# A change to a kernel

A Trainium2 kernel in Tile. Each change is traced through the code before it is run; then its result is given, and at the end why.

## The inputs

From the reference program:

~~~python
D_MODEL = 1024
BATCH = 1
SEQ = 1024
DEPTH = 1
D_MIX = D_MODEL
ATTN_HEADS = 8
ATTN_KV_HEADS = 2
ATTN_HEAD_DIM = 64
ATTN_GROUP = ATTN_HEADS // ATTN_KV_HEADS
WINDOW = 128
BLOCK = 128
N_BUCKETS = 32
MAX_DISTANCE = 128
GDN_HEADS = 4
GDN_HEAD_DIM = 128
CONV_K = 5
CHUNK = 64
N_DIR = 2
D_FF = 4 * D_MODEL
EPS = 1e-6
ATTN_Q = ATTN_HEADS * ATTN_HEAD_DIM
ATTN_KV = ATTN_KV_HEADS * ATTN_HEAD_DIM
GDN_W = GDN_HEADS * GDN_HEAD_DIM
D_IN = ATTN_Q + 2 * ATTN_KV + 4 * GDN_W + 2 * N_DIR * GDN_HEADS
SPLIT_POINTS = (ATTN_Q,
                ATTN_Q + ATTN_KV,
                ATTN_Q + 2 * ATTN_KV,
                ATTN_Q + 2 * ATTN_KV + 3 * GDN_W,
                ATTN_Q + 2 * ATTN_KV + 4 * GDN_W,
                ATTN_Q + 2 * ATTN_KV + 4 * GDN_W + N_DIR * GDN_HEADS)
kernel_name = "hymba_swa_gdn_relu2_encoder"
_drawn_inputs = setup_inputs
def setup_inputs(seed: int = 0) -> dict:
    key = jax.random.key(seed)
    ks = jax.random.split(key, 16)
    nrm = lambda k, shape, scale: jax.random.normal(k, shape, dtype=jnp.float32) * scale
    gain = lambda k, shape: 1.0 + 0.02 * jax.random.normal(k, shape, dtype=jnp.float32)
    dt = jnp.exp(jax.random.uniform(ks[7], (DEPTH, N_DIR, GDN_HEADS), minval=math.log(1e-3), maxval=math.log(1e-1)))
    return {
        "x": nrm(ks[0], (BATCH, SEQ, D_MODEL), 1.0),
        "norm_mix_w": gain(ks[1], (DEPTH, D_MODEL)),
        "w_in": nrm(ks[2], (DEPTH, D_MODEL, D_IN), D_MODEL ** -0.5),
        "rel_bias": nrm(ks[3], (N_BUCKETS, ATTN_HEADS), 0.5),
        "attn_sink": nrm(ks[4], (DEPTH, ATTN_HEADS), 1.0),
        "conv_w": nrm(ks[5], (DEPTH, CONV_K, 3 * GDN_W), CONV_K ** -0.5),
        "gdn_a_log": jnp.log(jax.random.uniform(ks[6], (DEPTH, N_DIR, GDN_HEADS), minval=1.0, maxval=16.0)),
        "gdn_dt_bias": dt + jnp.log(-jnp.expm1(-dt)),
        "gdn_norm_w": gain(ks[8], (DEPTH, GDN_HEAD_DIM)),
        "w_out": nrm(ks[9], (DEPTH, D_MIX, D_MODEL), D_MIX ** -0.5),
        "norm_ffn_w": gain(ks[10], (DEPTH, D_MODEL)),
        "w_ffn_in": nrm(ks[11], (DEPTH, D_MODEL, D_FF), D_MODEL ** -0.5),
        "w_ffn_out": nrm(ks[12], (DEPTH, D_FF, D_MODEL), D_FF ** -0.5),
        "norm_final_w": gain(ks[13], (D_MODEL,)),
    }
def setup_inputs(seed=0):
    import zlib
    import numpy as np
    out = dict(_drawn_inputs(seed))
    spreads = {}
    factors = {'norm_mix_w': 3.943,
     'attn_sink': 64.0,
     'gdn_norm_w': 6.504,
     'norm_ffn_w': 11.493,
     'norm_final_w': 20.031,
     'rel_bias': 3.047}
    for name, (base, spread) in spreads.items():
        noise = np.random.default_rng([zlib.crc32(name.encode()), seed]).standard_normal(out[name].shape)
        drawn = base * np.exp(spread * noise) if base else spread * noise
        out[name] = __import__('jax').numpy.asarray(drawn.astype(out[name].dtype))
    for name, factor in factors.items():
        out[name] = (out[name] * factor).astype(out[name].dtype)
    return out
~~~

## The kernel

This version passes the check below. Parts that the changes do not touch are left out, as marked.

~~~python
import itertools
import numpy as np
import concourse.bass as bass
import concourse.tile as tile
from concourse import mybir
from concourse.masks import make_identity
F32 = mybir.dt.float32
F32R = mybir.dt.float32r
BF16 = mybir.dt.bfloat16
AF = mybir.ActivationFunctionType
ALU = mybir.AluOpType
AX = mybir.AxisListType
P = 128
SEQ = 1024
D = 1024
NT = SEQ // P
NK = D // P
HALF = 512
GH = 4
DFF = 4096
EPS = 1e-6
WINDOW = 128
NBUCKETS = 32
MAXDIST = 128
NEG = -1e30
C_AQ, C_AK, C_AV = 0, 512, 640
C_GQ, C_GK, C_GV, C_Z, C_AB = 768, 1280, 1792, 2304, 2816
SECOND = ("P1", "P2", "P6", "P5", "P7", "P3", "P4")
SECOND_RIGHT = {"P1": "B11", "P2": "B21", "P6": "T2", "P5": "T1", "P7": "T3", "P3": "B22", "P4": "N4"}
def bucket_onehot():
# ... lines 31 to 42 left out
    return out
def weave(*streams):
    live = [[0.0, i, g, w] for i, (g, w) in enumerate(streams)]
    while live:
        s = min(live, key=lambda e: (e[0], e[1]))
        try:
            v = next(s[2])
            s[0] += v / s[3]
            yield v
        except StopIteration:
            live.remove(s)
def run(gen):
    for _ in gen:
        pass
def chain(*gens):
    for g in gens:
        yield from g
class Block:
    def __init__(self, tc, io):
        self.tc, self.nc, self.io = tc, tc.nc, io
        self.n = 0
    def name(self, tag):
        self.n += 1
        return f"{tag}_{self.n}"
    def buf(self, tag, bufs, shape, dt=F32):
        return self.pool.tile(list(shape), dt, name=self.name(tag), tag=tag, bufs=bufs)
    def pg(self, shape=(P, SEQ), dt=F32):
        return self.buf("pg", 28, shape, dt)
    def sc(self, shape=(P, SEQ), dt=F32):
        return self.buf("sc", 4, shape, dt)
    def wr(self, shape=(P, 4, 256), dt=F32):
        return self.buf("wr", 4, shape, dt)
    def wh(self, shape=(P, SEQ), dt=F32R):
        return self.buf("wh", 3, shape, dt)
    def wl(self, shape=(P, SEQ), dt=F32R):
        return self.buf("wl", 3, shape, dt)
    def pt(self, shape=(P, HALF), dt=F32):
        return self.buf("pt", 12, shape, dt)
    def small(self, shape, bufs=12, tag="sm", dt=F32):
        return self.few.tile(list(shape), dt, name=self.name(tag), tag=tag, bufs=bufs)
    def ps(self, tag, shape=(P, HALF)):
        return self.psum.tile(list(shape), F32, name=self.name(tag), tag=tag, bufs=4)
    def split(self, raw, h, l, eng=None):
        nc = self.nc
        nc.scalar.copy(out=h, in_=raw)
        (eng or nc.gpsimd).tensor_tensor(out=l, in0=raw, in1=h.bitcast(F32), op=ALU.subtract)
    def mm3(self, ps, wh, wl, xh, xl, first, last, onto=False):
        nc = self.nc
        nc.tensor.matmul(ps, wh, xh, start=first, stop=False, skip_group_check=onto)
        nc.tensor.matmul(ps, wh, xl, start=False, stop=False, skip_group_check=onto)
        nc.tensor.matmul(ps, wl, xh, start=False, stop=last, skip_group_check=onto)
    def setup(self):
        nc, io, c = self.nc, self.io, self.const
        t = lambda name, shape, dt=F32: c.tile(list(shape), dt, name=name)
# ... lines 97 to 104 left out
        nc.gpsimd.memset(self.nhalf_exp, -0.5)
        rows = self.sc((77, P))
        for r, src in ((0, io["conv_w"].rearrange("o k (c p) -> (o k c) p", p=P)),
                       (60, io["norm_mix_w"].rearrange("o (k p) -> (o k) p", p=P)),
                       (68, io["norm_ffn_w"].rearrange("o (k p) -> (o k) p", p=P)), (76, io["gdn_norm_w"])):
            nc.scalar.dma_start(out=rows[r:r + src.shape[0], :], in_=src)
        ps = self.ps("psB", (P, 77))
# ... lines 112 to 116 left out
    def setup2(self):
        nc, io, c = self.nc, self.io, self.const
        t = lambda name, shape, dt=F32: c.tile(list(shape), dt, name=name)
# ... lines 120 to 122 left out
        self.tri = []
        for d, (cm, step) in enumerate(((-1, 1), (1, -1))):
            u = t(f"tri{d}", (P, P))
            nc.gpsimd.affine_select(out=u, in_=ones, pattern=[[step, P]], compare_op=ALU.is_ge, fill=0.0,
                                    base=0, channel_multiplier=cm)
            self.tri.append(u)
        self.identb = t("identb", (P, P), BF16)
        nc.gpsimd.tensor_copy(out=self.identb, in_=self.ident)
        self.maskb = []
        for d in range(2):
            m = t(f"maskb{d}", (P, P), BF16)
            nc.gpsimd.tensor_scalar(out=m, in0=self.tri[d], scalar1=-1.0, scalar2=-NEG, op0=ALU.add, op1=ALU.mult)
            self.maskb.append(m)
        self.selb, self.zero = t("selb", (P, 16), BF16), t("zero", (P, 1))
        nc.gpsimd.memset(self.zero, 0.0)
# ... lines 138 to 146 left out
        self.ssk, self.irk, self.rk2 = (self.head.tile([P, GH, NT], F32, name=n) for n in ("ssk", "irk", "rk2"))
        self.ssq = t("ssq", (P, GH, NT))
    def rstd(self, ss, out):
        nc = self.nc
        nc.gpsimd.tensor_scalar(out=ss, in0=ss, scalar1=1.0 / D, scalar2=EPS, op0=ALU.mult, op1=ALU.add)
        nc.gpsimd.tensor_tensor(out=out, in0=ss, in1=self.nhalf_exp[:, :1], op=ALU.pow)
    def load_x(self, t):
        x = self.pg((P, D))
        self.nc.sync.dma_start(out=x, in_=self.io["x"][0, t * P:(t + 1) * P, :])
        return x
    def norm_rows(self, x, dst=None):
        nc = self.nc
        ss, rs = self.small((P, 1)), self.small((P, 1))
        xs = dst if dst is not None else x
        scr = self.pt((P, D), BF16)
        nc.scalar.activation(out=scr, in_=x, func=AF.Square, accum_out=ss)
        self.rstd(ss, rs)
        nc.vector.tensor_scalar(out=xs, in0=x, scalar1=rs, scalar2=None, op0=ALU.mult)
        return xs
    def transpose_row(self, row, i, ps, k):
        self.nc.tensor.transpose(ps[:, i * P:(i + 1) * P], row[:, k * P:(k + 1) * P], self.ident)
    def split_rows(self, ps, w, k, out):
        nc = self.nc
        t = self.pg((P, 2, HALF), F32R)
        nc.scalar.activation(out=t[:, 0], in_=ps, func=AF.Copy, scale=w[:, k:k + 1])
        nc.vector.scalar_tensor_tensor(out=t[:, 1], in0=ps, scalar=w[:, k:k + 1], in1=t[:, 0].bitcast(F32),
                                       op0=ALU.mult, op1=ALU.subtract)
        out.append(t)
    def transpose_split(self, rows, w, pstag, out):
        for k in range(NK):
            ps = self.ps(pstag)
            for i in range(4):
                self.transpose_row(rows[i], i, ps, k)
            self.split_rows(ps, w, k, out)
            yield 0.5
    def transpose_first(self, rows, w, out):
        ps = [self.ps("psA" if k < 4 else "psB") for k in range(NK)]
        for i in range(4):
            for k in range(NK):
                self.transpose_row(rows[i], i, ps[k], k)
        for k in range(NK):
            self.split_rows(ps[k], w, k, out)
    def load_w(self, srcs):
        raws = []
        for kh in range(2):
            raw = self.wr()
            for sl, ap in srcs(kh):
                self.nc.sync.dma_start(out=raw[:, :, sl], in_=ap)
            raws.append(raw)
        return raws
    def w_cols(self, w, c0, n):
        return lambda kh: [(slice(0, n), w[kh * 512:(kh + 1) * 512, c0:c0 + n].rearrange("(k p) c -> p k c", p=P))]
    def split_w(self, raws, view):
        h, l = self.wh((P, NK, P)), self.wl((P, NK, P))
        for kh in range(2):
            self.split(view(raws[kh]), h[:, 4 * kh:4 * kh + 4, :], l[:, 4 * kh:4 * kh + 4, :])
        return h, l
    def gemm(self, ws, xs, pstag):
        ps = self.ps(pstag)
        for k in range(NK):
            self.mm3(ps, ws[0][:, k, :], ws[1][:, k, :], xs[k][:, 0], xs[k][:, 1], k == 0, k == NK - 1)
        return ps
    def pair(self, raws, order=None):
        ws = []
        for half in range(2):
            for i in range(2):
                if half == 0:
                    ws.append(self.split_w(raws, lambda r: r[:, :, i * P:(i + 1) * P]))
                yield i, half, self.gemm(ws[i], self.xt[half], "psA")
    def load_ab(self):
        raw = self.wr((P, NK, 16))
        self.nc.sync.dma_start(out=raw, in_=self.io["w_in"][0, :, C_AB:C_AB + 16].rearrange("(k p) c -> p k c", p=P))
        return raw
    def proj_ab(self, raw):
        nc = self.nc
        wt = self.wh((P, 2, NK, 32))
        whl, whz = wt[:, 0], wt[:, 1]
        nc.scalar.copy(out=whl[:, :, 0:16], in_=raw)
        nc.gpsimd.tensor_tensor(out=whl[:, :, 16:32], in0=raw, in1=whl[:, :, 0:16].bitcast(F32), op=ALU.subtract)
        nc.vector.tensor_copy(out=whz[:, :, 0:16], in_=whl[:, :, 0:16].bitcast(F32))
        zero = self.small((P, NK * 16), bufs=1, tag="zab")
        nc.gpsimd.memset(zero, 0.0)
        nc.vector.tensor_copy(out=whz[:, :, 16:32], in_=zero.rearrange("p (k c) -> p k c", k=NK))
        ab = self.sc((32, SEQ))
        for half in range(2):
            ps = self.ps("psA")
            for k in range(NK):
                x = self.xt[half][k]
                nc.tensor.matmul(ps[:32, :], whl[:, k, :], x[:, 0], start=k == 0, stop=False)
                nc.tensor.matmul(ps[:32, :], whz[:, k, :], x[:, 1], start=False, stop=k == NK - 1)
            nc.vector.tensor_copy(out=ab[:, half * HALF:(half + 1) * HALF], in_=ps[:32, :])
            yield
        ps = self.ps("psB", (P, NT, 32))
# ... lines 240 to 245 left out
    def gates(self, ps):
        nc = self.nc
        c = self.const
        mk = lambda name: c.tile([P, NT, 8], F32, name=name)
        tmp = lambda: self.small((P, NT, 8), bufs=6, tag="gt")
        vt = nc.vector
        bc = lambda a: a.unsqueeze(1).to_broadcast([P, NT, 8])
        u, nb = tmp(), tmp()
        vt.tensor_tensor(out=u, in0=ps[:, :, 0:8], in1=bc(self.dtb), op=ALU.add)
# ... lines 255 to 277 left out
        for d in range(2):
            sl = slice(4 * d, 4 * d + 4)
            nc.tensor.matmul(gps[:, 0, :, sl], self.tri[d], g[:, :, sl], start=True, stop=True)
        nc.tensor.matmul(gps[:, 1], self.ones, g, start=True, stop=True)
        gc2 = self.small((P, NT, 8), bufs=1, tag="gc2")
        self.ngc, self.egc, self.negc, self.egl, self.ew = (mk(n) for n in ("ngc", "egc", "negc", "egl", "ew"))
# ... lines 284 to 287 left out
        nc.scalar.activation(out=self.egl, in_=gps[:, 1], func=AF.Exp)
        vt.tensor_tensor(out=self.ew, in0=gps[:, 1], in1=gc2, op=ALU.subtract)
        nc.scalar.activation(out=self.ew, in_=self.ew, func=AF.Exp)
        tp = self.ps("psB", (64, P))
        nc.tensor.transpose(tp, gc2.rearrange("p c x -> p (c x)"), self.ident)
        rr = self.sc((64, 2, P))
        part = self.small((64, 3, P), bufs=1, tag="gparts", dt=BF16)
        nc.scalar.copy(out=part[:, 0, :], in_=tp)
        vt.tensor_copy(out=rr[:, 0, :], in_=part[:, 0, :])
        vt.tensor_tensor(out=rr[:, 1, :], in0=tp, in1=rr[:, 0, :], op=ALU.subtract)
        vt.tensor_copy(out=part[:, 1, :], in_=rr[:, 1, :])
        vt.tensor_copy(out=rr[:, 0, :], in_=part[:, 1, :])
        vt.tensor_tensor(out=part[:, 2, :], in0=rr[:, 1, :], in1=rr[:, 0, :], op=ALU.subtract)
        self.grow = c.tile([P, GH, P], BF16, name="grow")
# ... lines 302 to 306 left out
    def conv_silu(self, ct, raw, out):
        nc = self.nc
        acc = self.sc((P, SEQ)) if out is None else out
        w = self.conv[:, ct, :]
        nc.vector.tensor_scalar(out=acc, in0=raw[:, 2:2 + SEQ], scalar1=w[:, 2:3], scalar2=None, op0=ALU.mult)
        for j in (0, 1, 3, 4):
            nc.vector.scalar_tensor_tensor(out=acc, in0=raw[:, j:j + SEQ], scalar=w[:, j:j + 1], in1=acc,
                                           op0=ALU.mult, op1=ALU.add)
        nc.scalar.activation(out=acc, in_=acc, func=AF.Silu)
        return acc
    def proj_conv(self, c0, kind, raws=None):
        nc = self.nc
        for p in range(2):
            if raws is None:
                raws = self.load_w(self.w_cols(self.io["w_in"][0], c0 + 256 * p, 256))
            bufs = []
            for i, half, ps in self.pair(raws):
                if half == 0:
                    raw = self.sc((P, SEQ + P))
                    nc.gpsimd.memset(raw[:, 0:2], 0.0)
                    nc.gpsimd.memset(raw[:, SEQ + 2:SEQ + 4], 0.0)
                    bufs.append(raw)
                raw = bufs[i]
                nc.scalar.copy(out=raw[:, 2 + half * HALF:2 + (half + 1) * HALF], in_=ps)
                yield 5.2
                if half == 1:
                    h = 2 * p + i
                    ct = {"q": 0, "k": 4, "v": 8}[kind] + h
                    out = None if kind == "v" else self.pg()
                    out = self.conv_silu(ct, raw, out)
                    getattr(self, "head_" + kind)(h, out)
            raws = None
    def transposed(self, src, half, tag="psB"):
        nc = self.nc
        ps = self.ps(tag, (P, 4, P))
        for i in range(4):
            o = half * HALF + i * P
            nc.tensor.transpose(ps[:, i, :], src[:, o:o + P], self.ident)
        return ps
    def sumsq(self, ps, dst):
        scr = self.small((P, P), bufs=2, tag="scr")
        for i in range(4):
            self.nc.scalar.activation(out=scr, in_=ps[:, i, :], func=AF.Square, accum_out=dst[:, i:i + 1])
# ... lines 350 to 353 left out
        for half in range(2):
# ... lines 355 to 367 left out
    def head_q(self, h, out):
        self.qT[h] = out
        self.nc.sync.dma_start(out=self.qtd[h], in_=out)
        for half in range(2):
            ps = self.transposed(out, half)
            self.sumsq(ps, self.ssq[:, h, 4 * half:4 * half + 4])
    def head_v(self, h, out):
        nc = self.nc
        for half in range(2):
            ps = self.transposed(out, half)
            v = self.pt((P, 4, P))
            sl = slice(4 * half, 4 * half + 4)
            nc.vector.tensor_tensor(out=v, in0=ps, in1=self.irk[:, h, sl].unsqueeze(2).to_broadcast([P, 4, P]), op=ALU.mult)
            nc.sync.dma_start(out=self.kvd[sl, :, 1, h, :].rearrange("c t d -> t c d"), in_=v)
    def proj_z(self):
        nc = self.nc
        for p in range(2):
            raws = self.load_w(self.w_cols(self.io["w_in"][0], C_Z + 256 * p, 256))
            for i, half, ps in self.pair(raws):
                z = self.pt()
                nc.scalar.activation(out=z, in_=ps, func=AF.Silu)
                nc.sync.dma_start(out=self.zd[2 * p + i, :, half * HALF:(half + 1) * HALF], in_=z)
                yield 5.2
    def proj_attn(self):
        nc = self.nc
        w = self.io["w_in"][0]
        raws = self.load_w(self.w_cols(w, C_AK, 256))
        lo, up = slice(0, 64), slice(64, 128)
        self.kh, self.kl = [self.pg(dt=F32R) for _ in range(2)], [self.pg(dt=F32R) for _ in range(2)]
        for v, o in enumerate((up, lo)):
            nc.vector.tensor_copy(out=self.kl[v][o, :], in_=self.zero[o, :].to_broadcast([64, SEQ]))
        self.va = self.pg((P, NT, P))
        for i, half, ps in self.pair(raws):
            tok = slice(half * HALF, (half + 1) * HALF)
            t = self.pt()
            nc.vector.tensor_copy(out=t, in_=ps)
            if i == 0:
                swap = self.pt()
                nc.sync.dma_start(out=swap[up, :], in_=t[lo, :])
                nc.sync.dma_start(out=swap[lo, :], in_=t[up, :])
                for v, (r, o) in enumerate(((lo, up), (up, lo))):
                    nc.scalar.copy(out=self.kh[v][r, tok], in_=t[r, :])
                    nc.scalar.copy(out=self.kh[v][o, tok], in_=swap[o, :])
                    nc.gpsimd.tensor_tensor(out=self.kl[v][r, tok], in0=t[r, :], in1=self.kh[v][r, tok].bitcast(F32),
                                            op=ALU.subtract)
            else:
                pv = self.transposed(t, 0)
                nc.vector.tensor_copy(out=self.va[:, 4 * half:4 * half + 4, :], in_=pv)
            yield 5.2
        for kv in range(2):
            raws = self.load_w(self.w_cols(w, C_AQ + 256 * kv, 256))
            for i, half, ps in self.pair(raws):
                q, qh = self.pt(), self.pt(dt=F32R)
                nc.vector.tensor_scalar(out=q, in0=ps, scalar1=0.125, scalar2=None, op0=ALU.mult)
                nc.scalar.copy(out=qh, in_=q)
                nc.gpsimd.tensor_tensor(out=q, in0=q, in1=qh.bitcast(F32), op=ALU.subtract)
                for part, t in enumerate((qh.bitcast(F32), q)):
                    o = 64 * (kv ^ part)
                    for g in range(2):
                        nc.sync.dma_start(out=self.qad[kv, 2 * i + g, o:o + 64, half * HALF:(half + 1) * HALF],
                                          in_=t[64 * g:64 * g + 64, :])
                if i == 1 and half == 0:
                    self.qs.append(self.query(0, kv))
                yield 5.2
    def bias_rows(self):
        nc = self.nc
        rb = self.small((NBUCKETS + 1, 8), bufs=1, tag="rb")
        nc.gpsimd.memset(rb[NBUCKETS:NBUCKETS + 1, :], 1.0)
        nc.sync.dma_start(out=rb[0:NBUCKETS, :], in_=self.io["rel_bias"])
        oh = self.pt((NBUCKETS + 1, 512))
        nc.sync.dma_start(out=oh, in_=self.io["onehot"])
        ps = self.ps("psB")
        nc.tensor.matmul(ps[:8, :], rb, oh, start=True, stop=True)
        row = self.pt((8, 512))
        nc.vector.tensor_copy(out=row, in_=ps[:8, :])
        nc.sync.dma_start(out=self.biasd, in_=row.unsqueeze(1).to_broadcast([8, 32, 512]))
    def bias_table(self):
        self.bias = []
        for b in range(4):
            t = self.pg((P, 2, 3 * P))
            for m in range(4):
                src = bass.AP(tensor=self.biasd.tensor,
                              offset=self.biasd.offset + 2 * b * 32 * 512 + P - 1 - 32 * m,
                              ap=[[511, 32], [32 * 512, 2], [1, 3 * P]])
                self.nc.sync.dma_start(out=t[32 * m:32 * m + 32], in_=src)
            self.bias.append(t)
    def attn_scores(self, n, kv, mx, q, mk):
        nc = self.nc
        lo, hi = max(n - 1, 0), min(n + 2, NT)
        width, boff = (hi - lo) * P, (lo - (n - 1)) * P
        tiles = []
        for gp in range(2):
            s = mk((P, 2, 3 * P))
            for i in range(2):
                g = 2 * gp + i
                head = 4 * kv + g
                ps = self.ps("psA")
                keys = slice(lo * P, hi * P)
                nc.tensor.matmul(ps[:, :width], q[:, g, :], self.kh[kv][:, keys], start=True, stop=False)
                nc.tensor.matmul(ps[:, :width], q[:, g, :], self.kl[kv][:, keys], start=False, stop=True)
                nc.vector.tensor_tensor_reduce(out=s[:, i, :width], in0=ps[:, :width],
                                               in1=self.bias[head // 2][:, head % 2, boff:boff + width],
                                               op0=ALU.add, op1=ALU.max, scale=1.0, scalar=-3e38,
                                               accum_out=mx[:, g:g + 1])
            tiles.append(s)
        nm, es, sm = (self.small((P, 4), tag="nm", bufs=12) for _ in range(3))
        ns = self.nsink[:, 4 * kv:4 * kv + 4]
        nc.vector.scalar_tensor_tensor(out=nm, in0=mx, scalar=-1.0, in1=ns, op0=ALU.mult, op1=ALU.min)
        nc.vector.tensor_tensor(out=es, in0=nm, in1=ns, op=ALU.subtract)
        nc.scalar.activation(out=es, in_=es, func=AF.Exp)
        for g in range(4):
            s = tiles[g // 2][:, g % 2, :width]
            nc.scalar.activation(out=s, in_=s, func=AF.Exp, bias=nm[:, g:g + 1], accum_out=sm[:, g:g + 1])
        nc.vector.tensor_tensor(out=sm, in0=sm, in1=es, op=ALU.add)
        nc.vector.reciprocal(out=sm, in_=sm)
        for g in range(4):
            s = tiles[g // 2][:, g % 2, :width]
            (nc.gpsimd if g == 3 else nc.vector).tensor_scalar(out=s, in0=s, scalar1=sm[:, g:g + 1], scalar2=None,
                                                               op0=ALU.mult)
        return tiles, list(range(lo, hi))
    def attn_transpose(self, tiles, kbs):
        nc = self.nc
        out = []
        for j in range(len(kbs)):
            ps = self.ps("psA", (P, 4, P))
            for g in range(4):
                nc.tensor.transpose(ps[:, g, :], tiles[g // 2][:, g % 2, j * P:(j + 1) * P], self.ident)
            pt = self.pt((P, 4, P))
            nc.scalar.copy(out=pt, in_=ps)
            out.append(pt)
        return out
    def attn_value(self, n, pts, kbs):
        nc = self.nc
        ps = self.ps("psA")
        last = len(kbs) - 1
        for j in range(last, -1, -1):
            for kv in (1, 0):
                nc.tensor.matmul(ps[64 * kv:64 * kv + 64, :], self.va[:, kbs[j], 64 * kv:64 * kv + 64],
                                 pts[kv][j].rearrange("p g q -> p (g q)"), start=j == last, stop=j == 0)
        o = self.pt()
        nc.vector.tensor_copy(out=o, in_=ps)
        nc.sync.dma_start(out=self.mad[n], in_=o)
    def query(self, n, kv):
        q = self.pt((P, 4, P), F32R)
        self.nc.gpsimd.dma_start(out=q, in_=self.qad[kv, :, :, n * P:(n + 1) * P].rearrange("g c t -> c g t").bitcast(F32R))
        return q
    def attention(self):
        steps = [(n, kv) for n in range(NT) for kv in range(2)]
        qs = self.qs
        open_, pts = [], []
        def close():
            n, kv, tiles, kbs = open_.pop(0)
            pts.append(self.attn_transpose(tiles, kbs))
            yield 1.3
            if kv == 1:
                self.attn_value(n, pts[:], kbs)
                pts.clear()
                yield 2.6
        for i, (n, kv) in enumerate(steps):
            mk = self.pg if i % 3 == 2 else self.wr
            open_.append((n, kv, *self.attn_scores(n, kv, self.small((P, 4), tag="nm", bufs=12), qs.pop(0), mk)))
            if i + 2 < len(steps):
                qs.append(self.query(*steps[i + 2]))
            yield 1.3
            if len(open_) > 2:
                yield from close()
        while open_:
            yield from close()
    def prep(self):
        nc = self.nc
        self.diag = [self.pg((P, 32, 32)) for _ in range(2)]
        for c in range(NT):
            sl = slice(c * P, (c + 1) * P)
            gg, kq = self.ps("psB", (P, GH, P)), self.ps("psB", (P, GH, P))
            for h in range(GH):
                nc.tensor.matmul(gg[:, h, :], self.kT[h][:, sl], self.kT[h][:, sl], start=True, stop=True)
            for h in range(GH):
                nc.tensor.matmul(kq[:, h, :], self.kT[h][:, sl], self.qT[h][:, sl], start=True, stop=True)
            for d in range(2):
                dec, at = self.pt((P, GH, P)), self.pt((P, GH, P))
                rows = self.ps("psB", (P, GH, P))
                i = 2 * c + d
                nc.tensor.matmul(rows, self.selb[:, i:i + 1].to_broadcast([P, P]), self.grow, start=True, stop=False)
                nc.tensor.matmul(rows, self.identb, self.maskb[d].unsqueeze(1).to_broadcast([P, GH, P]),
                                 start=False, stop=True)
                for h in range(GH):
                    i = 4 * d + h
                    nc.scalar.activation(out=dec[:, h, :], in_=rows[:, h, :], func=AF.Exp,
                                         bias=self.ngc[:, c, i:i + 1])
                for h in range(GH):
                    i = 4 * d + h
                    nc.vector.scalar_tensor_tensor(out=at[:, h, :], in0=dec[:, h, :],
                                                   scalar=self.cc[:, c, i:i + 1], in1=gg[:, h, :],
                                                   op0=ALU.mult, op1=ALU.mult)
                for q in range(4):
                    r = slice(32 * q, 32 * q + 32)
                    nc.scalar.copy(out=self.diag[d][r, :, 4 * c:4 * c + 4].rearrange("p i h -> p h i"),
                                   in_=at[r, :, r])
                nc.sync.dma_start(out=self.atd[c, :, d], in_=at)
                nc.vector.tensor_tensor(out=dec, in0=dec, in1=kq, op=ALU.mult)
                nc.sync.dma_start(out=self.pd[c, :, d], in_=dec)
                yield 1.5
    def eliminate(self, d):
        nc = self.nc
        mk = self.sc if d else self.pg
        m = mk((P, 32, 32))
        nc.vector.transpose(out=m.rearrange("p a b -> p (a b)"), in_=self.diag[d].rearrange("p a b -> p (a b)"))
        t = mk((P, 32, 32))
        tf = t.rearrange("p a b -> p (a b)")
        nc.gpsimd.memset(tf, 0.0)
        nc.gpsimd.memset(tf[:, 0:1024:33], 1.0)
        elim = self.pt((P, HALF))
        yield 1.1
        for k in (range(31) if d == 0 else range(31, 0, -1)):
            rr, xx = (slice(k + 1, 32), slice(0, k + 1)) if d == 0 else (slice(0, k), slice(k, 32))
            nr, nx = rr.stop - rr.start, xx.stop - xx.start
            tmp = elim[:, :nr * nx].rearrange("p (a b) -> p a b", a=nr)
            nc.vector.tensor_tensor(out=tmp, in0=m[:, rr, k:k + 1].to_broadcast([P, nr, nx]),
                                    in1=t[:, k:k + 1, xx].to_broadcast([P, nr, nx]), op=ALU.mult)
            nc.vector.tensor_tensor(out=t[:, rr, xx], in0=t[:, rr, xx], in1=tmp, op=ALU.subtract)
            yield 0.55
        self.tdiag[d] = t
    def diag_blocks(self, d):
        nc = self.nc
        mk = self.sc if d else self.pg
        a, b = mk((P, 32, 32)), mk((P, 32, 32))
        nc.vector.transpose(out=b.rearrange("p a b -> p (a b)"), in_=self.tdiag[d].rearrange("p a b -> p (a b)"))
        nc.vector.transpose(out=a, in_=self.tdiag[d].rearrange("p i x -> p x i"))
        self.ct[d], self.ctt[d] = a, b
        yield 2.4
    def invert(self, tt, steps):
        nc = self.nc
        blk = lambda q: slice(32 * q, 32 * q + 32)
        ct, ctt = self.ct, self.ctt
        pairs = (((0, 1), (2, 3)), ((1, 0), (3, 2)))
        sub = ((0, 1), (3, 2))
        lo, hi = slice(0, 64), slice(64, 128)
        ends = ((lo, hi), (hi, lo))
        flat = lambda a: a.rearrange("p c h x -> p (c h) x")
        for i in steps:
            ns = slice(8 * i, 8 * i + 8)
            at = []
            for d in range(2):
                a = self.pg((P, 2, GH, P))
                nc.sync.dma_start(out=a, in_=self.atd[2 * i:2 * i + 2, :, d].rearrange("c p h x -> p c h x"))
                at.append(flat(a))
                tt[d][i] = self.pg((P, 2, GH, P)) if d or i < 2 else (self.wl if i % 2 else self.wh)((P, 2, GH, P), F32)
                nc.gpsimd.memset(tt[d][i].rearrange("p c h x -> p (c h x)"), 0.0)
            t = [flat(tt[d][i]) for d in range(2)]
            for d in range(2):
                for q in range(4):
                    nc.scalar.copy(out=t[d][blk(q), :, blk(q)], in_=ctt[d][blk(q), :, ns].rearrange("p x n -> p n x"))
            px = self.ps("psB", (P, 8, 32))
            for n in range(8):
                for j in range(2):
                    for d in range(2):
                        s, e = pairs[d][j]
                        nc.tensor.matmul(px[blk(e), n, :], at[d][blk(s), n, blk(e)], ct[d][blk(s), :, 8 * i + n],
                                         start=True, stop=True)
            x32 = self.pt((P, 8, 32))
            nc.scalar.copy(out=x32, in_=px)
# ... lines 629 to 670 left out
    def scan(self, d, tt, between={}):
# ... lines 672 to 675 left out
        for step, c in enumerate(order):
# ... lines 677 to 694 left out
            def product(g, left, right):
                ps = self.ps("psB", (P, 2, P))
                for h in range(g.start, g.stop):
                    nc.tensor.matmul(ps[:, h - g.start, :], left(h), right[:, h, :], start=True, stop=True)
                return ps
            def heads(g):
                return [(h, h - g.start, 4 * d + h) for h in range(g.start, g.stop)]
            def col(a, g):
                return a[:, c, 4 * d + g.start:4 * d + g.stop].unsqueeze(2).to_broadcast([P, 2, P])
# ... lines 704 to 745 left out
            yield 2.6
    def load_wout(self, part, ks=range(4)):
        nc = self.nc
        w = self.io["w_out"][0]
# ... lines 750 to 763 left out
    def out_gemm(self, h, mh, ml, wo):
        nc = self.nc
        for nh in range(2):
            sl = slice(nh * HALF, (nh + 1) * HALF)
            ps = self.ps("psA")
            for j, k in enumerate((3, 0, 1, 2)):
                self.mm3(ps, mh[:, k, :], ml[:, k, :], wo[k][0][:, sl], wo[k][1][:, sl], j == 0, j == 3)
            nc.vector.tensor_tensor(out=h[:, sl], in0=h[:, sl], in1=ps, op=ALU.add)
            yield 2.6
    def out_attn(self):
        while len(self.wo[0]) < 4:
            yield 0.5
        for c in range(NT - 1, -1, -1):
            mix = self.wr((P, 4, P))
            self.nc.sync.dma_start(out=mix, in_=self.mad[c].rearrange("p (g q) -> p g q", g=4))
            mh, ml = self.pt((P, 4, P), F32R), self.pt((P, 4, P), F32R)
            self.split(mix, mh, ml)
            self.h[c] = self.load_x(c)
            yield from self.out_gemm(self.h[c], mh, ml, self.wo[0])
# ... lines 783 to 798 left out
        ps = self.ps("psA", (P, GH, P))
# ... lines 800 to 805 left out
    def out_all(self, chunks):
        while len(self.wo[1]) < 4:
            yield 0.5
        ready = []
        for n, c in enumerate(chunks):
            while c not in self.scanned:
                yield 0.5
            while len(ready) < 3 and n + len(ready) < len(chunks) and chunks[n + len(ready)] in self.scanned:
                ready.append(self.out_gdn(chunks[n + len(ready)]))
            yield from self.out_gemm(self.h[c], *ready.pop(0), self.wo[1])
            self.nc.sync.dma_start(out=self.hd[c], in_=self.h[c])
            self.summed.append(c)
            if c < 4 and len(self.rows) >= 4:
                self.norm_h(c)
    def norm_h(self, c):
        self.rows[c] = self.norm_rows(self.h[c], self.sc((P, D)) if c < 4 else None)
    def norm_half(self, half):
        for c in range(4 * half + 3, 4 * half - 1, -1):
            if c not in self.rows:
                self.norm_h(c)
    def token_block(self, rows, k):
        ps = self.ps("psB")
        for i in range(4):
            self.transpose_row(rows[i], i, ps, k)
        return ps
    def operand(self, name, raw, dve):
        t = self.pg((P, 2, HALF), F32R)
        self.nc.scalar.copy(out=t[:, 0], in_=raw)
        (self.nc.vector if dve else self.nc.gpsimd).tensor_tensor(out=t[:, 1], in0=raw, in1=t[:, 0].bitcast(F32),
                                                                  op=ALU.subtract)
        self.X[name].append(t)
# ... lines 837 to 887 left out
    def load_w1(self, g):
        return self.load_w(self.w_cols(self.io["w_ffn_in"][0], 256 * g, 256))
    PRODUCTS = {"P1": ("A11", "B11", "wh"), "P2": ("A12", "B21", "wl"), "P6": ("S2", "T2", "sc"),
                "P5": ("S1", "N1", "sc"), "P7": ("S3", "T3", "wh"), "P3": ("S4", "B22", "wl"),
                "P4": ("A22", "N4", "sc")}
    def columns(self, raws, early=0):
        nc, v = self.nc, self.nc.vector
        a = {f"A{i + 1}{kh + 1}": raws[kh][:, :, i * P:(i + 1) * P] for i in range(2) for kh in range(2)}
        ops = {}
        def take(*names):
            for p in names:
                src, _, tag = self.PRODUCTS[p]
                t = getattr(self, tag)((P, 2, 4, P), F32R)
                self.split(a[src], t[:, 0], t[:, 1])
                ops[p] = t
        a["S1"] = self.pt((P, 4, P))
        v.scalar_tensor_tensor(out=a["S1"], in0=a["A21"], scalar=-1.0, in1=a["A22"], op0=ALU.mult, op1=ALU.subtract)
        a["S3"] = a["A21"]
        v.tensor_tensor(out=a["S3"], in0=a["A11"], in1=a["A21"], op=ALU.subtract)
        if early:
            take("P7")
        if early == 2:
            a["S2"], a["S4"] = self.pt((P, 4, P)), self.pt((P, 4, P))
        else:
            take("P1", "P2")
            a["S2"], a["S4"] = a["A11"], a["A12"]
        v.scalar_tensor_tensor(out=a["S2"], in0=a["S1"], scalar=-1.0, in1=a["A11"], op0=ALU.mult, op1=ALU.subtract)
        v.tensor_tensor(out=a["S4"], in0=a["A12"], in1=a["S2"], op=ALU.subtract)
        if early:
            take("P3")
            return ops, take
        take("P6", "P5", "P7", "P3", "P4")
        return ops
    def product(self, ps, ops, p, first=True):
        x, o = self.X[self.PRODUCTS[p][1]], ops[p]
        for k in range(4):
            self.mm3(ps, o[:, 0, k], o[:, 1, k], x[k][:, 0], x[k][:, 1], first and k == 0, k == 3, not first)
    def add_to(self, in0, in1, out=None):
        out = in1 if out is None else out
        self.nc.vector.tensor_tensor(out=out, in0=in0, in1=in1, op=ALU.add)
        return out
    def copied(self, ps):
        t = self.pt()
        self.nc.scalar.copy(out=t, in_=ps)
        return t
    def act(self, c):
        self.nc.scalar.activation(out=c, in_=c, func=AF.Relu)
        self.nc.scalar.activation(out=c, in_=c, func=AF.Square)
        return c
    def keep(self, g, p, t):
        self.nc.scalar.dma_start(out=self.sd[g, SECOND.index(p)], in_=t)
    def early(self, ops):
        d, c = self.ps("psA"), self.ps("psA")
        self.product(d, ops, "P7")
        yield 2.8
        x7 = self.copied(d)
        self.product(c, ops, "P3")
        yield 2.8
        ops["early"] = d, c, x7
    def pair_products(self, g, ops, then={}):
# ... lines 948 to 988 left out
        self.keep(g, "P3", s4)
    def load_second(self, n, part):
        out = []
        for k in range(4):
            t = (self.wr if part == 0 else (self.wh, self.wl, self.sc, self.sc)[k])((P, 2, HALF), F32)
            f = (2 * (4 * n + k) + part) * P
            self.nc.sync.dma_start(out=t, in_=self.io["w_ffn_out"][0, f:f + P, :].rearrange("p (h c) -> p h c", h=2))
            out.append({f"B{part + 1}{h + 1}": t[:, h] for h in range(2)})
        return out
# ... lines 998 to 1022 left out
    def load_h(self, half, side):
        sl = slice(side * HALF, (side + 1) * HALF)
        for t in range(4 * half, 4 * half + 4):
            self.nc.sync.dma_start(out=self.h[t][:, sl], in_=self.hd[t][:, sl])
    def second_products(self, n, p, left, right, banks, last):
# ... lines 1028 to 1030 left out
        lo, hi = slice(0, HALF), slice(HALF, D)
        for i in range(4):
            ps = banks[bank, i] = self.ps(tag) if tag else banks[bank, i]
            tk = slice(i * P, (i + 1) * P)
            for k in range(4):
                self.mm3(ps, left[k][:, 0, tk], left[k][:, 1, tk], right[k][:, 0], right[k][:, 1],
                         tag is not None and k == 0, k == 3, tag is None)
            u2 = self.u2[i // 2][:, i % 2]
            if p == "P6" and n == 0:
                nc.scalar.copy(out=u2, in_=ps)
                continue
            dst = {"P1": self.h[i][:, lo], "P2": self.h[i][:, lo], "P6": u2, "P5": self.h[4 + i][:, hi],
                   "P7": self.h[4 + i][:, hi], "P3": self.h[i][:, hi], "P4": self.h[4 + i][:, lo]}[p]
            if p == "P4" and last and i == 3:
                self.finish_last(7, ps)
                continue
            nc.vector.tensor_tensor(out=dst, in0=dst, in1=ps, op=ALU.add)
            if last and p == "P6":
                for d in (self.h[i][:, hi], self.h[4 + i][:, hi], self.h[4 + i][:, lo]):
                    nc.gpsimd.tensor_tensor(out=d, in0=d, in1=u2, op=ALU.add)
            if last and p in ("P3", "P4"):
                self.finish(i if p == "P3" else 4 + i)
    def finish_last(self, t, ps):
        nc = self.nc
        lo, hi = slice(0, HALF), slice(HALF, D)
        h = self.h[t]
        ss, rs = self.small((P, 2)), self.small((P, 1))
        scr, hw, o = self.pt((P, HALF), BF16), [self.pt(), self.pt()], [self.pt(), self.pt()]
        nc.scalar.activation(out=scr, in_=h[:, hi], func=AF.Square, accum_out=ss[:, 1:2])
        nc.gpsimd.tensor_tensor(out=hw[1], in0=h[:, hi], in1=self.w_fin[:, hi], op=ALU.mult)
        nc.vector.tensor_tensor(out=h[:, lo], in0=h[:, lo], in1=ps, op=ALU.add)
        nc.scalar.activation(out=scr, in_=h[:, lo], func=AF.Square, accum_out=ss[:, 0:1])
        nc.vector.tensor_tensor(out=hw[0], in0=h[:, lo], in1=self.w_fin[:, lo], op=ALU.mult)
        nc.vector.tensor_tensor(out=ss[:, 0:1], in0=ss[:, 0:1], in1=ss[:, 1:2], op=ALU.add)
        self.rstd(ss[:, 0:1], rs)
        nc.scalar.activation(out=o[0], in_=hw[0], func=AF.Copy, scale=rs)
        nc.vector.tensor_scalar(out=o[1], in0=hw[1], scalar1=rs, scalar2=None, op0=ALU.mult)
        for i, sl in enumerate((lo, hi)):
            (nc.scalar, nc.sync)[i].dma_start(out=self.io["out"][0, t * P:(t + 1) * P, sl], in_=o[i])
    def finish(self, t):
        nc = self.nc
        ss, rs = self.small((P, 1)), self.small((P, 1))
        scr = self.pt((P, D), BF16)
        nc.scalar.activation(out=scr, in_=self.h[t], func=AF.Square, accum_out=ss)
        self.rstd(ss, rs)
        o = self.wr((P, D))
        nc.vector.scalar_tensor_tensor(out=o, in0=self.h[t], scalar=rs, in1=self.w_fin, op0=ALU.mult, op1=ALU.mult)
        nc.sync.dma_start(out=self.io["out"][0, t * P:(t + 1) * P, :], in_=o)
    def build(self):
        tc, nc = self.tc, self.nc
        with (
            tc.tile_pool(name="head", bufs=1) as self.head,
            tc.tile_pool(name="pool", bufs=1) as self.pool,
            tc.tile_pool(name="const", bufs=1) as self.const,
            tc.tile_pool(name="few", bufs=1) as self.few,
            tc.tile_pool(name="psum", bufs=1, space=bass.MemoryType.PSUM) as self.psum,
            tc.tile_pool(name="dram", bufs=1, space=bass.MemoryType.DRAM) as dram,
        ):
            d = lambda name, shape: dram.tile(list(shape), F32, name=name)
            self.biasd = d("biasd", (8, 32, 512))[:]
            self.hd, self.sd = d("hd", (NT, P, D))[:], d("sd", (DFF // 256, 7, P, HALF))[:]
            self.gcd = dram.tile([3, 64, P], BF16, name="gcd")[:]
            self.zd, self.mad = d("zd", (GH, P, SEQ))[:], d("mad", (NT, P, HALF))[:]
            self.qad = d("qad", (2, 4, P, SEQ))[:]
            self.ktd, self.qtd = d("ktd", (GH, P, SEQ))[:], d("qtd", (GH, P, SEQ))[:]
            self.kvd = d("kvd", (NT, P, 2, GH, P))[:]
            self.pd, self.atd = d("pd", (NT, P, 2, GH, P))[:], d("atd", (NT, P, 2, GH, P))[:]
            self.phases()
    def phases(self):
        nc = self.nc
        w = self.io["w_in"][0]
        self.setup()
        xs = [self.load_x(t) for t in range(4)]
        raw_ab = self.load_ab()
        raw_k = self.load_w(self.w_cols(w, C_GK, 256))
        xs += [self.load_x(t) for t in range(4, NT)]
        self.setup2()
        self.kT, self.qT, self.o, self.h = ([None] * NT for _ in range(4))
        self.xt = []
        ab, k = self.proj_ab(raw_ab), self.proj_conv(C_GK, "k", raw_k)
        for half in range(2):
            rows = [self.norm_rows(xs[4 * half + i]) for i in range(4)]
            self.xt.append([])
            if half == 0:
                self.transpose_first(rows, self.w_mix, self.xt[half])
                next(ab)
            else:
                run(weave((itertools.islice(k, 2), 10.4),
                          (self.transpose_split(rows, self.w_mix, "psB", self.xt[half]), 4.0)))
                next(ab)
        run(ab)
        run(k)
        run(self.proj_conv(C_GQ, "q"))
        self.sq2 = self.const.tile([P, GH, NT], F32, name="sq2")
        nc.vector.tensor_scalar(out=self.sq2, in0=self.ssq, scalar1=EPS, scalar2=float(P), op0=ALU.add, op1=ALU.mult)
        nc.vector.reciprocal(out=self.sq2, in_=self.sq2)
        self.tdiag = [None, None]
        self.bias_rows()
        tt = [[None] * 4, [None] * 4]
        self.ct, self.ctt = [None, None], [None, None]
        self.kc, self.qc = [None] * 4, [None] * 4
        self.qs = []
        self.wo, self.hnt, self.scanned, self.summed, self.rows = [{}, {}], [None, None], set(), [], {}
        run(weave((chain(self.proj_conv(C_GV, "v"), self.proj_z(), self.proj_attn()), 145.0),
                  (chain(self.prep(), self.eliminate(0), self.diag_blocks(0), self.eliminate(1), self.diag_blocks(1),
                         self.invert(tt, (0, 1))), 100.0)))
        self.bias_table()
        self.X = {n: [] for n in ("B11", "B21", "B22", "N1", "T2", "T3", "N4")}
        cols, rest = {}, {}
        def output():
            yield from self.attention()
            yield from self.out_attn()
            cols[0], rest[0] = self.columns(self.load_w1(0), 1)
            out = self.out_all(range(NT - 1, -1, -1))
            while len(self.summed) < 4:
                yield next(out)
            yield from weave((out, 20.0), (self.tokens_second(), 9.0))
        w_attn = {3: self.load_wout(0, (0,)), 5: self.load_wout(0, (1,)), 7: self.load_wout(0, (3,))}
        w_gdn = {1: self.load_wout(1, (0,)), 2: self.load_wout(1, (1, 2)), 4: self.load_wout(1, (3,))}
        run(weave((output(), 100.0),
                  (chain(self.invert(tt, (2, 3)), self.scan(0, tt[0], w_attn), self.load_wout(0, (2,)),
                         self.scan(1, tt[1], w_gdn)), 95.0)))
        ng = DFF // 256
        self.norm_half(0)
        cols[1], rest[1] = self.columns(self.load_w1(1), 2)
        run(weave((chain(self.early(cols[0]), self.early(cols[1])), 10.0), (self.tokens_first(), 12.0)))
        rest[0]("P6", "P5", "P4")
        steps = [(n, p) for n in range(ng // 4) for p in SECOND]
        ops, banks, w2 = {}, {}, {}
        def prepare(i):
            n, p = steps[i]
            if p == "P1" and n:
                w2[n] = self.load_second(n, 0)
                for a, b in zip(w2[n], self.load_second(n, 1)):
                    a.update(b)
            ops[i] = self.second_operands(n, w2[n], p)
        def after_p6():
            self.h[0:4] = [self.pg((P, D)) for _ in range(4)]
            self.load_h(0, 0)
            for a, b in zip(w2[0], self.load_second(0, 1)):
                a.update(b)
        def after_p3():
            self.h[4:8] = [self.pg((P, D)) for _ in range(4)]
            self.u2 = [self.pg((P, 2, HALF)) for _ in range(2)]
            prepare(1)
        for g in range(ng):
# ... lines 1177 to 1179 left out
            elif g + 1 < ng:
                cols[g + 1] = self.columns(self.load_w1(g + 1))
            else:
                w2[0] = self.load_second(0, 0)
                then = {"P2": lambda: prepare(0), "P6": after_p6, "P3": after_p3}
            self.pair_products(g, cols.pop(g), then)
        for i, (n, p) in enumerate(steps):
            if 0 < i and i + 1 < len(steps):
                prepare(i + 1)
            if 0 < i < 4:
                self.load_h(*((1, 1), (0, 1), (1, 0))[i - 1])
            last = n == ng // 4 - 1
            if last and p == "P1":
                self.w_fin = self.wl((P, D), F32)
                nc.sync.dma_start(out=self.w_fin, in_=self.io["norm_final_w"].unsqueeze(0).to_broadcast([P, D]))
            self.second_products(n, p, *ops.pop(i), banks, last)
_INS = ["x", "norm_mix_w", "w_in", "rel_bias", "attn_sink", "conv_w", "gdn_a_log", "gdn_dt_bias", "gdn_norm_w", "w_out",
        "norm_ffn_w", "w_ffn_in", "w_ffn_out", "norm_final_w"]
def kernel(**inputs):
    import concourse.bacc as bacc
    from concourse.bass_utils import run_bass_kernel_spmd
    nc = bacc.Bacc("TRN2", target_bir_lowering=False, num_devices=1)
    arrays = {f"in_{n}": np.ascontiguousarray(inputs[n]) for n in _INS}
    arrays["in_onehot"] = bucket_onehot()
    io = {n[3:]: nc.dram_tensor(n, a.shape, mybir.dt.from_np(a.dtype), kind="ExternalInput").ap()
          for n, a in arrays.items()}
    io["out"] = nc.dram_tensor("out", (1, SEQ, D), F32, kind="ExternalOutput").ap()
    with tile.TileContext(nc, schedule_with_timeline_sim=True) as tc:
        Block(tc, io).build()
    r = run_bass_kernel_spmd(nc, [arrays], core_ids=[0])
    return r.results[0]["out"]
~~~

## The check

Each version is built for the chip and then run in the instruction-level simulator with its race detector on. The run must end, and the outputs must be finite and agree with the reference within bounds. A version can fail by a data race, a semaphore race, a deadlock, NaN or inf, wrong values, a read of memory that it has not written, or a refusal by the build. The simulator fills memory that was never written with NaN and refuses most reads of bytes that still belong to an earlier tile. Tile gives a tile its slot at its first write; tiles of one tag take their slots in the order in which the code first writes them, while other ready work may be reordered; a deadlock over slots is found when the kernel is built.

## Change 1, to the kernel above

~~~diff
--- before.py
+++ after.py
@@ -196,8 +196,9 @@
         return raws
     def w_cols(self, w, c0, n):
         return lambda kh: [(slice(0, n), w[kh * 512:(kh + 1) * 512, c0:c0 + n].rearrange("(k p) c -> p k c", p=P))]
-    def split_w(self, raws, view):
-        h, l = self.wh((P, NK, P)), self.wl((P, NK, P))
+    def split_w(self, raws, view, tags=None):
+        hi, lo = tags or (self.wh, self.wl)
+        h, l = hi((P, NK, P), F32R), lo((P, NK, P), F32R)
         for kh in range(2):
             self.split(view(raws[kh]), h[:, 4 * kh:4 * kh + 4, :], l[:, 4 * kh:4 * kh + 4, :])
         return h, l
@@ -414,21 +415,33 @@
                 pv = self.transposed(t, 0)
                 nc.vector.tensor_copy(out=self.va[:, 4 * half:4 * half + 4, :], in_=pv)
             yield 5.2
+        self.qw = {}
         for kv in range(2):
             raws = self.load_w(self.w_cols(w, C_AQ + 256 * kv, 256))
-            for i, half, ps in self.pair(raws):
-                q, qh = self.pt(), self.pt(dt=F32R)
-                nc.vector.tensor_scalar(out=q, in0=ps, scalar1=0.125, scalar2=None, op0=ALU.mult)
-                nc.scalar.copy(out=qh, in_=q)
-                nc.gpsimd.tensor_tensor(out=q, in0=q, in1=qh.bitcast(F32), op=ALU.subtract)
-                for part, t in enumerate((qh.bitcast(F32), q)):
-                    o = 64 * (kv ^ part)
-                    for g in range(2):
-                        nc.sync.dma_start(out=self.qad[kv, 2 * i + g, o:o + 64, half * HALF:(half + 1) * HALF],
-                                          in_=t[64 * g:64 * g + 64, :])
-                if i == 1 and half == 0:
-                    self.qs.append(self.query(0, kv))
+            for i in range(2):
+                tags = (self.sc, self.sc) if kv and i else (self.wh, self.wl)
+                self.qw[kv, i] = self.split_w(raws, lambda r: r[:, :, i * P:(i + 1) * P], tags)
+                self.store_query(kv, i, 0)
                 yield 5.2
+            self.qs.append(self.query(0, kv))
+    def store_query(self, kv, i, half):
+        nc = self.nc
+        ps = self.gemm(self.qw[kv, i], self.xt[half], "psA")
+        q, qh = self.pt(), self.pt(dt=F32R)
+        nc.vector.tensor_scalar(out=q, in0=ps, scalar1=0.125, scalar2=None, op0=ALU.mult)
+        nc.scalar.copy(out=qh, in_=q)
+        nc.gpsimd.tensor_tensor(out=q, in0=q, in1=qh.bitcast(F32), op=ALU.subtract)
+        for part, t in enumerate((qh.bitcast(F32), q)):
+            o = 64 * (kv ^ part)
+            for g in range(2):
+                nc.sync.dma_start(out=self.qad[kv, 2 * i + g, o:o + 64, half * HALF:(half + 1) * HALF],
+                                  in_=t[64 * g:64 * g + 64, :])
+    def proj_late(self):
+        for kv in range(2):
+            for i in range(2):
+                self.store_query(kv, i, 1)
+                yield 5.2
+        self.late = True
     def bias_rows(self):
         nc = self.nc
         rb = self.small((NBUCKETS + 1, 8), bufs=1, tag="rb")
@@ -509,7 +522,7 @@
         nc.sync.dma_start(out=self.mad[n], in_=o)
     def query(self, n, kv):
         q = self.pt((P, 4, P), F32R)
-        self.nc.gpsimd.dma_start(out=q, in_=self.qad[kv, :, :, n * P:(n + 1) * P].rearrange("g c t -> c g t").bitcast(F32R))
+        self.nc.sync.dma_start(out=q.bitcast(F32), in_=self.qad[kv, :, :, n * P:(n + 1) * P].rearrange("g c t -> c g t"))
         return q
     def attention(self):
         steps = [(n, kv) for n in range(NT) for kv in range(2)]
@@ -527,6 +540,8 @@
             mk = self.pg if i % 3 == 2 else self.wr
             open_.append((n, kv, *self.attn_scores(n, kv, self.small((P, 4), tag="nm", bufs=12), qs.pop(0), mk)))
             if i + 2 < len(steps):
+                while steps[i + 2][0] * P >= HALF and not self.late:
+                    yield 0.5
                 qs.append(self.query(*steps[i + 2]))
             yield 1.3
             if len(open_) > 2:
@@ -1129,7 +1144,7 @@
         tt = [[None] * 4, [None] * 4]
         self.ct, self.ctt = [None, None], [None, None]
         self.kc, self.qc = [None] * 4, [None] * 4
-        self.qs = []
+        self.qs, self.late = [], False
         self.wo, self.hnt, self.scanned, self.summed, self.rows = [{}, {}], [None, None], set(), [], {}
         run(weave((chain(self.proj_conv(C_GV, "v"), self.proj_z(), self.proj_attn()), 145.0),
                   (chain(self.prep(), self.eliminate(0), self.diag_blocks(0), self.eliminate(1), self.diag_blocks(1),
@@ -1138,7 +1153,7 @@
         self.X = {n: [] for n in ("B11", "B21", "B22", "N1", "T2", "T3", "N4")}
         cols, rest = {}, {}
         def output():
-            yield from self.attention()
+            yield from weave((self.proj_late(), 30.0), (self.attention(), 20.0))
             yield from self.out_attn()
             cols[0], rest[0] = self.columns(self.load_w1(0), 1)
             out = self.out_all(range(NT - 1, -1, -1))
~~~

### Trace

1. The hunks, in order.
 - `split_w` gains `tags`; the default stays `wh`/`wl`, 4 KiB F32R tiles per partition.
 - `proj_attn` keeps four query weight pairs in `self.qw`: three in `wh`/`wl`, (1,1) in two `sc` slots. Only half 0 is projected there.
 - `store_query` is the old body: one `psA` bank, two `pt` tiles, stores into `qad`.
 - `proj_late` projects half 1 and sets `self.late`.
 - `query` moves from the gpsimd queue with F32R on both sides to the sync queue with F32 on both sides (`q.bitcast(F32)`).
 - `attention` yields until `self.late` before loading rows with n >= 4.
 - `phases` initialises `late` and weaves `proj_late` with `attention`.

2. `split_w` and the lambda. `lambda r: r[:, :, i * P:(i + 1) * P]` is called inside `split_w` before `i` changes, so the right columns are taken. Each `sc` tile holds 8*128*4 = 4096 bytes, and the tag already holds (P, 1152) F32 tiles of 4608 bytes. Shapes close.

3. Do three held `wh`/`wl` pairs block a later first write? (0,0), (0,1) and (1,0) fill all three slots of each tag. The next printed user is `invert` at i = 2, which takes a `wh` tile for `tt[0][2]`; i = 3 takes a `wl` tile. In the weave that holds `output()`, `output()` is resumed first and traces `store_query(0, 0, 1)`, the final reader of pair (0,0). The slot's release therefore depends on a gemm that needs neither `invert` nor a new `wh` slot. No cycle.

4. Do the `sc` slots of (1,1) collide with `eliminate(1)` and `diag_blocks(1)`? Those take m, t and then a, b, and a, b must outlive `invert(2,3)`. If the query pair came between t and a, the four slots would be m, t, and the pair, with a waiting on t, which a itself reads. The weave decides the order. `prep` gives 16*1.5 = 24; `eliminate(0)` adds 1.1 + 31*0.55 = 18.15; `diag_blocks(0)` adds 2.4; `eliminate(1)` adds 18.15, so a, b are traced at 62.7/100 = 0.627. The pair is traced after 8 + 8 + 4 + 3 = 23 yields, 119.6/145 = 0.825. By then a, b own two slots, and m, t can be released without it. 2 + 2 = 4 fits.

5. `pg`, with `xt[1]` (8 of 28 slots) living longer. From the printed lines, on entering the weave that holds `output()`: 8 for `xt[1]`, 2 for `ct[0]`/`ctt[0]`, 5 for `kh`, `kl`, `va`, 4 for `tt` of i = 0, 1, and 4 for `bias`: 23. `invert` i = 2 adds two `a` tiles and `tt[1][2]`: 26. Attention step 2 adds two: 28. Could step 5 need slots before `xt[1]` is freed? Inner progress: each late step adds 5.2/30 = 0.173, each attention yield of 1.3 adds 0.065. Late(1,1) is traced at the 0.52 tie, which the lower stream index wins, before attention step 4. So only one pg-using step precedes it. The late gemms need no pg tile, and their psA banks are drained into `pt`. No cycle shows, though lines of `invert` and `scan` are left out.

6. Does `attention` read rows of `qad` that are not stored? `query(n, kv)` with n <= 3 reads columns below 512, written by half 0. The first n = 4 load is asked for at i = 6; `steps[8][0] * P` is 512, so it yields until `late`. Were `late` still unset there, each 0.5 yield would raise attention's count past `proj_late`'s, so `proj_late` would get another turn. The flag is set only after all four stores have been traced, so Tile sees each write before the read. `self.qs` holds query(0,0) and query(0,1) in pop order. These close.

7. `store_query` numbers. For kv = 0, the high part goes to rows 0-63 and the residual to 64-127; for kv = 1 they are swapped by `kv ^ part`. Heads 2i + g are unchanged. `kh`, `kl` pair with them as before. No value fault here.

8. The `query` operand. `attn_scores` issues `nc.tensor.matmul(ps[:, :width], q[:, g, :], self.kh[kv][:, keys], ...)` with `q` an F32R tile as the stationary operand. Who writes F32R into it? Before, a gpsimd DMA with an F32R destination. The Trainium skill's DMA page states that a float32r destination always casts, and that casting belongs to the gpsimd path only. That DMA was the step which put rounded values in `q`. Now a sync DMA copies plain F32 bytes.

9. Are the bytes in `qad` rounded already? `qh` is written by `nc.scalar.copy` into F32R, so its half is. The residual comes from `nc.gpsimd.tensor_tensor(out=q, in0=q, in1=qh.bitcast(F32), op=ALU.subtract)`, whose output `q` is `self.pt()`, plain F32. So 64 of the 128 partitions of every query tile hold bits that no instruction rounded to F32R, and the sole writer of the whole tile has dtype F32.

10. Is that a numerical fault or an operand fault? Numerically the unrounded low bits lie in a residual that is already small against `qh`, so the effect would stay far below any likely bound. As an operand it stands alone: the other printed F32R matmul inputs (weights, `xt`, `kh`, `kl`, `mh`/`ml`, `self.X`) have writers with F32R outputs. Even zeros are made so: `whz[:, :, 16:32]` is filled by a copy from an F32 `zero` tile, and `self.kl[v][o, :]` by a copy from `self.zero`, where a memset through a bitcast would have been shorter. This points to a builder requirement that an F32R matmul operand be produced by a rounding write. The Trainium skill does not state this requirement, so it is an inference from the code's construction.

11. The DMA itself: F32 to F32 with no cast is legal on sync; the shapes are 128 x 4 x 128 with 512-byte runs. Race aspects close through the tile's dependencies, since the bitcast is of the same tile.

12. Weighing. Slots, order and indices close on the printed lines, the tightest being `pg` at 28 and `sc` at 4. The exposed point is `out=q.bitcast(F32)`: it removes the rounding write ahead of the F32R score matmuls. If the builder demands that write, refusal comes on every schedule and before any run; if it does not, the version should pass with nearly unchanged values. The forecast is a refusal by the build.

Verdict before the run: the build refuses it (chance of passing: 33 in 100).

### Result

The version passed the check. It also gave the right result on a Trainium2 chip.

## Why change 1 passed

A near version was refused by the build:

~~~text
ValueError: only gpsimd can initiate dmas that cast (dtypes that differ, or float32r to float32r), but attempted to cast in_=AP(tensor=Tile(name='qad_78', shape=VecI64([2, 4, 128, 1024]), dtype=dt.float32r, base_partition=0, manual_sbuf_range=None, manual_base_name=None, donated_from=None), offset=0, ap=[[1024, 128], [131072, 4], [1, 128]], const_val=None, runtime_checks=(), dep_tracking_offset=None) to out=AP(tensor=Tile(name='pt_395_2948', shape=VecI64([128, 4, 128]), dtype=dt.float32r, base_partition=0, manual_sbuf_range=None, manual_base_name=None, donated_from=None), offset=0, ap=[[512, 128], [128, 4], [1, 128]], const_val=None, runtime_checks=(), dep_tracking_offset=None)
[cut]
~~~

From that version to this one:

~~~diff
--- before.py
+++ after.py
@@ -523,5 +523,5 @@
     def query(self, n, kv):
         q = self.pt((P, 4, P), F32R)
-        self.nc.sync.dma_start(out=q, in_=self.qad[kv, :, :, n * P:(n + 1) * P].rearrange("g c t -> c g t").bitcast(F32R))
+        self.nc.sync.dma_start(out=q.bitcast(F32), in_=self.qad[kv, :, :, n * P:(n + 1) * P].rearrange("g c t -> c g t"))
         return q
     def attention(self):
~~~

The likeliest break was the operand pair of the moved query load. `query` goes from the gpsimd queue to `nc.sync.dma_start`, while its tile stays F32R. The near version put F32R on both sides, and the build refused it: "only gpsimd can initiate dmas that cast (dtypes that differ, or float32r to float32r)". The message prints both operands as `dt.float32r`, the `qad` source and the `pt` destination. The DMA page of the Trainium skill states the same rule: a float32r destination always casts, and a cast belongs to the gpsimd path.

The passing line writes `out=q.bitcast(F32)` and drops `.bitcast(F32R)` from the source. Both sides are then F32, so sync makes a plain copy into the same bytes, and the matmul still reads `q` as F32R. The build accepted that F32R stationary operand although its only writer is an F32 DMA.

The values hold as well. Half of each query tile comes from `qh`, already rounded by `nc.scalar.copy`; the other half is the small residual. The order holds by `while steps[i + 2][0] * P >= HALF and not self.late:`, so the stores of half 1 are traced before the first load with n = 4.

The trace in hindsight. Step 10 went wrong. From the habit of F32R-writing producers, such as the copy into `whz[:, :, 16:32]`, it inferred a builder rule that each F32R matmul operand needs a rounding write. Step 12 then forecast a refusal from that inference alone. The printed code showed only that the other printed F32R operands had such a writer, which does not show that this copy needs one; step 11 had already found the DMA legal, and step 10 had found the numerical effect small.

Step 8 quoted the right rule, that a float32r destination casts, and step 11 applied it: with both sides viewed as F32 there is no cast, so the sync DMA is legal.

Step 5 holds: three earlier late yields give 0.52, and attention reaches 0.52 at the end of step 3, after six yields of 0.065 and one of 0.13 with those of `close()` counted, so only step 2 has taken `pg` tiles before late(1,1). Its end, a pass over `pg` slots, agrees with the build.

To carry over. When a DMA with a float32r operand moves from gpsimd to sync, check that both sides are viewed as F32, since float32r to float32r counts as a cast. Do not forecast a refusal of an F32 DMA from a DRAM tile such as `qad` into an F32R operand from a coding habit that no printed rule backs.
